# A change to a kernel

A Trainium2 kernel in Tile for eight cores. Each change is traced through the code before it is run; then its result is given, and at the end why.

## The inputs

From the reference program:

~~~python
D_MODEL = 1024
BATCH = 1
SEQ = 2048
DEPTH = 1
CHUNK = 64
N_PREV_CHUNKS = 8
BAND = N_PREV_CHUNKS + 1
D_MIX = D_MODEL
HEAD_DIM = 64
ATTN_WIDTH = D_MIX // 2
N_ATTN_HEADS = ATTN_WIDTH // HEAD_DIM
CONV_WIDTH = D_MIX // 4
CONV_K = 3
POOL_WIDTH = D_MIX - ATTN_WIDTH - CONV_WIDTH
POOL_WINDOWS = (2, 4, 8, 16)
N_POOL_GROUPS = len(POOL_WINDOWS)
POOL_GROUP = POOL_WIDTH // N_POOL_GROUPS
REL_CLIP = 128
D_IN = 3 * ATTN_WIDTH + 3 * CONV_WIDTH + POOL_WIDTH
D_FF = 4 * D_MODEL
EPS = 1e-6
NEG_INF = -1e30
kernel_name = "hybrid_chunked_attn_conv_pool_trunk"
_drawn_inputs = setup_float32
def setup_float32(seed: int = 0) -> dict:
    key = jax.random.key(0)
    ks = jax.random.split(key, 13)
    f32 = jnp.float32
    L = DEPTH
    x = jax.random.normal(ks[0], (BATCH, SEQ, D_MODEL), f32)
    norm1_g = 1.0 + 0.05 * jax.random.normal(ks[1], (L, D_MODEL), f32)
    w_in = jax.random.normal(ks[2], (L, D_MODEL, D_IN), f32) * D_MODEL ** -0.5
    q_norm_g = 1.0 + 0.05 * jax.random.normal(ks[3], (L, HEAD_DIM), f32)
    k_norm_g = 1.0 + 0.05 * jax.random.normal(ks[4], (L, HEAD_DIM), f32)
    rel_bias = 0.1 * jax.random.normal(ks[5], (L, N_ATTN_HEADS, 2 * REL_CLIP + 1), f32)
    conv_w = jax.random.normal(ks[6], (L, CONV_K, CONV_WIDTH), f32) * CONV_K ** -0.5
    pool_w = jax.random.normal(ks[7], (L, N_POOL_GROUPS, POOL_GROUP, POOL_GROUP), f32) * POOL_GROUP ** -0.5
    pool_scale = 0.5 + 0.1 * jax.random.normal(ks[8], (L, POOL_WIDTH), f32)
    w_out = jax.random.normal(ks[9], (L, D_MIX, D_MODEL), f32) * D_MIX ** -0.5
    norm2_g = 1.0 + 0.05 * jax.random.normal(ks[10], (L, D_MODEL), f32)
    w_mlp1 = jax.random.normal(ks[11], (L, D_MODEL, D_FF), f32) * D_MODEL ** -0.5
    w_mlp2 = jax.random.normal(ks[12], (L, D_FF, D_MODEL), f32) * D_FF ** -0.5
    return {"x": x, "norm1_g": norm1_g, "w_in": w_in, "q_norm_g": q_norm_g,
            "k_norm_g": k_norm_g, "rel_bias": rel_bias, "conv_w": conv_w,
            "pool_w": pool_w, "pool_scale": pool_scale, "w_out": w_out,
            "norm2_g": norm2_g, "w_mlp1": w_mlp1, "w_mlp2": w_mlp2}
def setup_float32(seed=0):
    import zlib
    import numpy as np
    out = dict(_drawn_inputs(seed))
    spreads = {}
    factors = {'q_norm_g': 8.0, 'k_norm_g': 8.0, 'rel_bias': 8.0}
    for name, (base, spread) in spreads.items():
        noise = np.random.default_rng([zlib.crc32(name.encode()), seed]).standard_normal(out[name].shape)
        drawn = base * np.exp(spread * noise) if base else spread * noise
        out[name] = __import__('jax').numpy.asarray(drawn.astype(out[name].dtype))
    for name, factor in factors.items():
        out[name] = (out[name] * factor).astype(out[name].dtype)
    return out
def setup_inputs():
    return {k: jnp.asarray(v).astype(jnp.bfloat16) for k, v in setup_float32(0).items()}
~~~

## The kernel

This version passes the check below.

~~~python
from contextlib import ExitStack
import numpy as np
import concourse.bass as bass
import concourse.tile as tile
from concourse import mybir
from concourse.libnrt import (
    PhysicalAddress,
    get_dma_mask_from_physical,
    logical_to_physical_core_id,
)
from concourse.masks import make_identity
BF = mybir.dt.bfloat16
F32 = mybir.dt.float32
ACT = mybir.ActivationFunctionType
ALU = mybir.AluOpType
POOL = mybir.EngineType.Pool
NCORE = 8
S = 2048
D = 1024
T = S // NCORE
NH = 8
DFF = 4096
EPS = 1e-6
NEG = -1e30
GROUPS = [list(range(8))]
def input_shard_spec():
    return {"x": (None, ("core_a", "core_b", "hbm"), None)}
def core_table():
    tab = np.zeros((NCORE, 128, 36), np.float32)
    tab[:, :, 0:32] = 1.0
    for t in range(2):
        for half in range(2):
            w = (2, 4, 8, 16)[2 * t + half]
            for pos in range(16):
                tab[0, 64 * half : 64 * half + 64, t * 16 + pos] = w / min(pos + 1, w)
    for r in range(NCORE):
        for hb in range(4):
            tab[r, :, 32 + hb] = 0.0 if 2 * r + hb >= 4 else NEG
    return tab
def routes(arm):
    rank = arm.logical % NCORE
    base = arm.logical - rank
    def to(q):
        dst = logical_to_physical_core_id(base + q, arm.node_id_4, trn_type="TRN2")
        return PhysicalAddress.from_phys(dst), get_dma_mask_from_physical(arm.pa.phys, dst)
    def lanes(q):
        src = logical_to_physical_core_id(base + q, arm.node_id_4, trn_type="TRN2")
        return get_dma_mask_from_physical(src, arm.pa.phys).bit_count()
    return rank, to, lanes
def kernel(tc, ins, outs):
    nc = tc.nc
    V, A, G, PE, SP = nc.vector, nc.scalar, nc.gpsimd, nc.tensor, nc.sync
    x_d = ins["x"][0]
    w_in, w_out = ins["w_in"][0], ins["w_out"][0]
    w1, w2 = ins["w_mlp1"][0], ins["w_mlp2"][0]
    out_d = outs[0][0]
    table = nc.inline_tensor(core_table(), name="core_table")
    with ExitStack() as es:
        const = es.enter_context(tc.tile_pool(name="const", bufs=1))
        wp = es.enter_context(tc.tile_pool(name="wp", bufs=11))
        act = es.enter_context(tc.tile_pool(name="act", bufs=1))
        tmp = es.enter_context(tc.tile_pool(name="tmp", bufs=2))
        psum = es.enter_context(
            tc.tile_pool(name="psum", bufs=1, space=bass.MemoryType.PSUM)
        )
        dram = es.enter_context(
            tc.tile_pool(name="dram", bufs=1, space=bass.MemoryType.DRAM)
        )
        es.enter_context(
            tc.manual_schedule(
                engines={
                    mybir.EngineType.PE, mybir.EngineType.Activation,
                    mybir.EngineType.DVE, POOL,
                }
            )
        )
        def mm_tile():
            return psum.tile([128, 512], F32, tag="mm", bufs=2, name="mm")
        def s_tile():
            return psum.tile([128, 1024], F32, tag="S", bufs=2, name="sps")
        def pt_tile():
            return psum.tile([128, 8, 128], BF, tag="PT", bufs=2, name="ptp")
        def pt32_tile():
            return psum.tile([128, 512], F32, tag="PT", bufs=2, name="pt32")
        xs = act.tile([128, 2, D], BF, name="xs")
        for t in range(2):
            SP.dma_start(out=xs[:, t, :], in_=x_d[t * 128 : (t + 1) * 128, :])
        loads = []
        def behind(dma, ins, why):
            tc.add_manual_dep(
                dma.ins, ins.ins.name,
                mybir.DependencyInfo(
                    mybir.DependencyClass.Sync, mybir.DependencyReason.DATA
                ),
                reason=why,
            )
        def load(dma):
            if len(loads) >= 3:
                behind(dma, loads[-3], "a short DMA queue for small transfers")
            loads.append(dma)
            return dma
        def win_chunk(w, c, name):
            t = wp.tile([128, 8, 256], BF, tag="w", name=name)
            return t, load(SP.dma_start(
                out=t[:],
                in_=w[:, c * 256 : (c + 1) * 256].rearrange("(k p) c -> p k c", p=128),
            ))
        def wide_chunk(w, c, kh, name):
            t = wp.tile([128, 4, 512], BF, tag="w", name=name)
            return t, load(SP.dma_start(
                out=t[:],
                in_=w[kh * 512 : (kh + 1) * 512, c * 512 : (c + 1) * 512].rearrange(
                    "(k p) c -> p k c", p=128
                ),
            ))
        cst = const.tile([32, 128], BF, name="cst")
        C_G1, C_G2, C_CW, C_PS = 0, 8, 16, 22
        V.memset(cst[:].bitcast(F32), 0.0)
        A.dma_start(
            out=cst[0:8, :], in_=ins["norm1_g"][0].rearrange("(k p) -> k p", p=128)
        )
        rb = const.tile([8, 257], BF, name="rb")
        A.dma_start(out=rb[:], in_=ins["rel_bias"][0])
        wide = {}
        for c in (1, 2, 0):
            for kh in range(2):
                wide[c, kh] = wide_chunk(w_in, c, kh, "win")[0]
        win = {}
        for c in (7, 9):
            win[c] = win_chunk(w_in, c, "win")[0]
        epst = const.tile([128, 2], F32, name="epst")
        V.memset(epst[:], EPS)
        warm = const.tile([128, 512], BF, name="warm")
        V.memset(warm[:].bitcast(F32), 0.0)
        A.activation(out=epst[:, 1:2], in_=epst[:, 0:1], func=ACT.Sqrt)
        ident = const.tile([128, 128], BF, name="ident")
        make_identity(nc, ident[:])
        for _ in range(6):
            ps = mm_tile()
            PE.matmul(ps[:], lhsT=warm[:, 0:128], rhs=warm[:], start=True, stop=True)
        rv = const.tile([8, 384], BF, name="rv")
        V.memset(rv[:, 383:384], 0.0)
        V.tensor_copy(out=rv[:, 0:127], in_=rb[:, 256:257].to_broadcast([8, 127]))
        V.tensor_copy(out=rv[:, 127:383], in_=rb[:, 256:0:-1])
        rvd = dram.tile([8, 384], BF, name="rvd")
        rap = rvd[:]
        rev = const.tile([128, 8, 256], BF, name="rev")
        G.dma_start(out=rvd[:], in_=rv[:])
        pid = nc.gpsimd.partition_id()
        tab = const.tile([128, 36], F32, name="tab")
        G.dma_start(
            out=tab[:],
            in_=table[bass.ds(pid, 1), :, :].rearrange("o p c -> (o p) c"),
        )
        kHalo = act.tile([128, 2, 4, 256], BF, name="kHalo")
        vh = act.tile([128, 2, 2, 512], BF, name="vh")
        uzh = act.tile([128, 36], F32, name="uzh")
        G.memset(kHalo[:].bitcast(F32), 0.0)
        G.memset(vh[:].bitcast(F32), 0.0)
        G.memset(uzh[:], 0.0)
        col1 = tc.collective(
            replica_groups=GROUPS, sems=3, alternate_barrier_sems=True,
            shared_outs=[kHalo[:], vh[:], uzh[:]],
        )
        c1 = col1.__enter__()
        cT = const.tile([128, 32], F32, name="cT")
        hT = act.tile([128, 8, T], BF, name="hT")
        ctp = mm_tile()
        PE.matmul(ctp[:, 0:8], lhsT=cst[0:8, :], rhs=ident[0:8, 0:8], start=True, stop=True)
        V.tensor_copy(out=cT[:, 0:8], in_=ctp[:, 0:8])
        ss = act.tile([128, 2], F32, name="ss")
        for t in range(2):
            junk = tmp.tile([128, D], BF, name="junk", bufs=1)
            A.activation(
                out=junk[:], in_=xs[:, t, :], func=ACT.Square, accum_out=ss[:, t : t + 1]
            )
            for kh in range(2):
                tp = pt_tile()
                for k in range(4):
                    kk = 4 * kh + k
                    PE.transpose(
                        tp[:, k, :], xs[:, t, kk * 128 : (kk + 1) * 128], ident[:]
                    )
                V.tensor_tensor(
                    out=hT[:, 4 * kh : 4 * kh + 4, t * 128 : (t + 1) * 128],
                    in0=tp[:, 0:4, :],
                    in1=cT[:, 4 * kh : 4 * kh + 4].unsqueeze(2).to_broadcast([128, 4, 128]),
                    op=ALU.mult,
                )
        rbc = const.tile([128, 8, 1], BF, name="rbc")
        A.dma_start(
            out=rbc[:],
            in_=ins["rel_bias"][0][:, 256:257].partition_broadcast(128),
        )
        gqk = const.tile([128, 2, 64], BF, name="gqk")
        for i, name in enumerate(("q_norm_g", "k_norm_g")):
            A.dma_start(out=gqk[:, i, :], in_=ins[name][0].partition_broadcast(128))
        A.dma_start(
            out=cst[8:16, :], in_=ins["norm2_g"][0].rearrange("(k p) -> k p", p=128)
        )
        A.dma_start(
            out=cst[16:22, :], in_=ins["conv_w"][0].rearrange("i (k p) -> (i k) p", p=128)
        )
        A.dma_start(
            out=cst[22:24, :], in_=ins["pool_scale"][0].rearrange("(k p) -> k p", p=128)
        )
        A.dma_start(
            out=rev[:],
            in_=bass.AP(rap.tensor, rap.offset, [[1, 128], [384, 8], [1, 256]]),
        )
        for _ in range(2):
            ps = mm_tile()
            PE.matmul(ps[:], lhsT=warm[:, 0:128], rhs=warm[:], start=True, stop=True)
        ms = act.tile([128, 2], F32, name="ms")
        V.tensor_scalar(
            out=ms[:], in0=ss[:], scalar1=1.0 / D, scalar2=EPS, op0=ALU.mult, op1=ALU.add
        )
        ems = act.tile([128, 2], F32, name="ems")
        V.tensor_scalar(out=ems[:], in0=ms[:], scalar1=EPS, scalar2=None, op0=ALU.mult)
        rp = act.tile([128, 2, 2], F32, name="rp")
        V.reciprocal(out=rp[:, 0, :], in_=ms[:])
        A.activation(out=rp[:, 1, :], in_=rp[:, 0, :], func=ACT.Sqrt)
        qz = act.tile([128, 2, 4, 256], BF, name="qz")
        V.memset(qz[0:64, 1].bitcast(F32), 0.0)
        V.memset(qz[64:128, 0].bitcast(F32), 0.0)
        ones = const.tile([128, 128], BF, name="ones")
        V.memset(ones[:], 1.0)
        bt = act.tile([128, 2, 8, 640], BF, tag="bt_ft", name="bt")
        def two(ap):
            return ap.rearrange("p (a t) -> p a t", a=2)
        iw = const.tile([128, 2], F32, name="iw")
        for t in range(2):
            for hf in range(2):
                V.memset(
                    iw[64 * hf : 64 * hf + 64, t : t + 1], 1.0 / (2, 4, 8, 16)[2 * t + hf]
                )
        G.tensor_tensor(
            out=two(tab[:, 0:32]), in0=two(tab[:, 0:32]),
            in1=iw[:].unsqueeze(2).to_broadcast([128, 2, 16]), op=ALU.mult,
        )
        flip = const.tile([128, 128], BF, name="flip")
        G.memset(flip[:], 0.0)
        G.affine_select(
            out=flip[:], in_=flip[:], compare_op=ALU.not_equal, fill=1.0, base=-127,
            pattern=[[1, 128]], channel_multiplier=1,
        )
        pw = const.tile([128, 2, 128], BF, name="pw")
        G.memset(pw[:].bitcast(F32), 0.0)
        for hf in range(2):
            lo = 64 * hf
            G.dma_start(
                out=pw[lo : lo + 64, :, lo : lo + 64],
                in_=ins["pool_w"][0].rearrange("(a b) c d -> b c a d", b=2)[hf],
            )
        mk = const.tile([128, 2, 384], BF, name="mk")
        for t in range(2):
            G.tensor_copy(
                out=mk[:, t, :].rearrange("p (b j) -> p b j", b=3),
                in_=tab[:, 32 + t : 35 + t].unsqueeze(2).to_broadcast([128, 3, 128]),
            )
            G.memset(mk[64:128, t, 0:64], NEG)
        G.memset(rev[64:128, :, 192:256], NEG)
        def rows_proj(dst, t, c, ks=range(8)):
            for k in ks:
                PE.matmul(
                    dst, lhsT=hT[:, k, t * 128 : (t + 1) * 128],
                    rhs=wide[c, k // 4][:, k % 4, :], start=(k == 0), stop=(k == 7),
                )
        def heads(ap):
            return ap.rearrange("p (h c) -> p h c", h=8)
        def head_sq(ps):
            sq = tmp.tile([128, 512], F32, tag="sq", name="sq")
            A.activation(out=sq[:], in_=ps, func=ACT.Square)
            return sq
        def head_norm(ps, t, gain, sq, between=lambda: None):
            src = ps
            if gain is not None:
                gp = tmp.tile([128, 512], F32, name="gp")
                V.tensor_tensor(
                    out=heads(gp[:]), in0=heads(ps),
                    in1=gain[:].to_broadcast([128, 8, 64]), op=ALU.mult,
                )
                src = gp[:]
            hs = tmp.tile([128, 8], F32, name="hs")
            V.tensor_reduce(
                out=hs[:], in_=heads(sq[:]), axis=mybir.AxisListType.X, op=ALU.add
            )
            V.tensor_scalar(
                out=hs[:], in0=hs[:], scalar1=1.0 / 64, scalar2=ems[:, t : t + 1],
                op0=ALU.mult, op1=ALU.add,
            )
            hi = tmp.tile([128, 8], F32, name="hi")
            V.reciprocal(out=hi[:], in_=hs[:])
            between()
            hr = tmp.tile([128, 8, 1], F32, name="hr")
            A.activation(out=hr[:, :, 0], in_=hi[:], func=ACT.Sqrt)
            nm = tmp.tile([128, 512], BF, name="nm")
            V.tensor_tensor(
                out=heads(nm[:]), in0=heads(src), in1=hr[:].to_broadcast([128, 8, 64]),
                op=ALU.mult,
            )
            return nm
        def flip4(nm):
            tp = pt_tile()
            for e in range(4):
                PE.transpose(tp[:, e, :], nm[:, e * 128 : (e + 1) * 128], ident[:])
            return tp
        kT = act.tile([128, 4, 256], BF, name="kT")
        vN = act.tile([128, 2, 512], BF, name="vN")
        kn = []
        kps = [s_tile() for _ in range(2)]
        for ks in (range(4), range(4, 8)):
            for t in range(2):
                rows_proj(kps[t][:, 0:512], t, 1, ks)
        for t in range(2):
            ps = kps[t]
            kn.append(head_norm(ps[:, 0:512], t, None, head_sq(ps[:, 0:512])))
        vps = [mm_tile() for _ in range(2)]
        def k_T(t):
            tp = flip4(kn[t])
            A.copy(out=kT[:, :, t * 128 : (t + 1) * 128], in_=tp[:, 0:4, :])
        def v_out(t):
            V.tensor_scalar(
                out=vN[:, t, :], in0=vps[t][:], scalar1=rp[:, 1, t : t + 1], scalar2=None,
                op0=ALU.mult,
            )
        rows_proj(vps[0][:], 0, 2)
        v_out(0)
        rows_proj(vps[1][:], 1, 2, range(4))
        k_T(0)
        rows_proj(vps[1][:], 1, 2, range(4, 8))
        qps = [s_tile()]
        rows_proj(qps[0][:, 0:512], 0, 0, range(2))
        k_T(1)
        v_out(1)
        def halo_send(dst, src, sem):
            for arm in tc.SwitchCoreId([POOL], n=256):
                rank, to, lanes = routes(arm)
                for step in (1, 2):
                    if rank + step < NCORE:
                        pa, mask = to(rank + step)
                        c1.remote_dma(
                            dst[:, 2 - step], src[:], remote_sem=sem,
                            pid=pa.pnc, routing_id=pa.rid, dma_engine_mask=mask,
                        )
                if rank == NCORE - 1 and dst is kHalo:
                    c1.wait_entry_barrier(synchronizes=[kHalo[:]])
        def halo_wait(dst, sem):
            for arm in tc.SwitchCoreId([POOL], n=256):
                rank, to, lanes = routes(arm)
                n = sum(lanes(rank - s) for s in (1, 2) if rank >= s)
                if n:
                    c1.wait_inc(sem, n, acquire=[dst[:]])
        rps = act.tile([128, 2, 4], BF, name="rps")
        rpf = rp[:].rearrange("p a t -> p (a t)")
        V.tensor_copy(out=rps[:, 0, :], in_=rpf)
        V.tensor_tensor(out=rps[:, 1, :], in0=rpf, in1=rps[:, 0, :], op=ALU.subtract)
        halo_send(kHalo, kT, c1.sems[0])
        dg = act.tile([128, 2, 4, 128], BF, name="dg")
        for part in range(2):
            G.tensor_tensor(
                out=dg[:, part], in0=ident[:].unsqueeze(1).to_broadcast([128, 4, 128]),
                in1=rps[:, part, :].unsqueeze(2).to_broadcast([128, 4, 128]), op=ALU.mult,
            )
        gq = const.tile([128, 1, 64], F32, name="gq")
        V.scalar_tensor_tensor(
            out=gq[:, 0, :], in0=gqk[:, 0, :], scalar=0.125, in1=gqk[:, 1, :],
            op0=ALU.mult, op1=ALU.mult,
        )
        rbf = const.tile([128, 8], F32, name="rbf")
        V.tensor_copy(out=rbf[:], in_=rbc[:, :, 0])
        def bt0_far(h):
            return V.tensor_scalar(
                out=bt[:, 0, h, 0:384], in0=mk[:, 0, :], scalar1=rbf[:, h : h + 1],
                scalar2=None, op0=ALU.add,
            )
        def bt1_far(h0, h1):
            G.tensor_tensor(
                out=bt[:, 1, h0:h1, 0:384],
                in0=mk[:, 1:2, :].to_broadcast([128, h1 - h0, 384]),
                in1=rbc[:, h0:h1].to_broadcast([128, h1 - h0, 384]), op=ALU.add,
            )
        bt1_far(0, 4)
        halo_wait(kHalo, c1.sems[0])
        halo_send(vh, vN, c1.sems[2])
        bt1_far(4, 8)
        for h in range(6):
            far = bt0_far(h)
        for c in (8, 6):
            win[c], d_ = win_chunk(w_in, c, "win")
            behind(d_, far, "weights behind the K exchange")
        def bias_near(i):
            ps = pt32_tile()
            PE.matmul(
                ps[:], lhsT=flip[:],
                rhs=rev[:, 2 * i : 2 * i + 2, :].rearrange("p h j -> p (h j)"),
                start=True, stop=True,
            )
            A.copy(
                out=bt[:, 1, 2 * i : 2 * i + 2, 384:640],
                in_=ps[:].rearrange("p (h j) -> p h j", h=2),
            )
        Rb = act.tile([128, 2, 256], F32, name="Rb")
        def norm_cols():
            ctp = mm_tile()
            PE.matmul(
                ctp[:, 0:24], lhsT=cst[0:32, :], rhs=ident[0:32, 8:32], start=True, stop=True
            )
            A.copy(out=cT[:, 8:32], in_=ctp[:, 0:24])
        def norm_rows():
            msp = mm_tile()
            for part in range(2):
                PE.matmul(
                    msp[:], lhsT=ones[:], rhs=dg[:, part].rearrange("p a t -> p (a t)"),
                    start=(part == 0), stop=(part == 1),
                )
            A.copy(out=Rb[:].rearrange("p a t -> p (a t)"), in_=msp[:])
        qn = []
        for t in range(2):
            if t:
                qps.append(s_tile())
            rows_proj(qps[t][:, 0:512], t, 0, range(0 if t else 2, 8))
            qsq = head_sq(qps[t][:, 0:512])
            for i in (2 * t, 2 * t + 1):
                bias_near(i)
            if t == 0:
                norm_cols()
                qn.append(head_norm(qps[0][:, 0:512], 0, gq, qsq, lambda: bt0_far(6)))
        norm_rows()
        def q_T(t):
            tp = flip4(qn[t])
            for hf in range(2):
                lo, hi = 64 * hf, 64 * hf + 64
                A.copy(
                    out=qz[lo:hi, hf, :, t * 128 : (t + 1) * 128], in_=tp[lo:hi, 0:4, :]
                )
        halo_wait(vh, c1.sems[2])
        mixT = act.tile([128, 8, T], BF, name="mixT")
        r2b = Rb[:, 0:1, :].to_broadcast([128, 2, 256])
        r1b = Rb[:, 1:2, :].to_broadcast([128, 2, 256])
        gcs = act.tile([128, 512], F32, name="gcs")
        gbs = act.tile([128, 512], F32, name="gbs")
        zt = act.tile([128, 2, 2 + T], F32, name="zt")
        ut = act.tile([128, 2, 16 + T], F32, name="ut")
        uzo = act.tile([128, 36], F32, name="uzo")
        conv_y = act.tile([128, 2, T], F32, name="conv_y")
        gts = {}
        def gate_mm(c, ns):
            if 0 in ns:
                gts[c] = gts[{6: 9, 8: 7}[c]] if c in (6, 8) else mm_tile()
            gps = gts[c]
            for n in ns:
                j, k = n // 8, n % 8
                PE.matmul(
                    gps[:, j * 256 : (j + 1) * 256],
                    lhsT=win[c][:, k, j * 128 : (j + 1) * 128], rhs=hT[:, k, :],
                    start=(k == 0), stop=(k == 7),
                )
        def gate7_out():
            V.tensor_tensor(out=two(gcs[:]), in0=two(gts[7][:]), in1=r2b, op=ALU.mult)
        def gate8_out():
            V.tensor_tensor(
                out=zt[:, :, 2:], in0=two(gts[8][:]), in1=two(gcs[:]), op=ALU.mult
            )
        def gate9_out():
            V.tensor_tensor(out=ut[:, :, 16:], in0=two(gts[9][:]), in1=r1b, op=ALU.mult)
            V.tensor_copy(out=two(uzo[:, 0:32]), in_=ut[:, :, T : T + 16])
        def uz_tail():
            V.tensor_copy(out=two(uzo[:, 32:36]), in_=zt[:, :, T : T + 2])
        def gate6_out():
            V.tensor_tensor(out=two(gbs[:]), in0=two(gts[6][:]), in1=r1b, op=ALU.mult)
        def conv(j, lo, hi):
            cw = lambda i: cT[:, C_CW + 2 * i + j : C_CW + 2 * i + j + 1]
            ya = tmp.tile([128, T], F32, name="cva")
            V.tensor_scalar(
                out=ya[:, lo:hi], in0=zt[:, j, lo:hi], scalar1=cw(0), scalar2=None,
                op0=ALU.mult,
            )
            for i, yb in ((1, tmp.tile([128, T], F32, name="cvb")), (2, conv_y[:, j])):
                V.scalar_tensor_tensor(
                    out=yb[:, lo:hi], in0=zt[:, j, lo + i : hi + i], scalar=cw(i),
                    in1=ya[:, lo:hi], op0=ALU.mult, op1=ALU.add,
                )
                ya = yb
        def uz_send():
            for arm in tc.SwitchCoreId([POOL], n=256):
                rank, to, lanes = routes(arm)
                if rank + 1 < NCORE:
                    pa, mask = to(rank + 1)
                    c1.remote_dma(
                        uzh[:], uzo[:], remote_sem=c1.sems[1],
                        pid=pa.pnc, routing_id=pa.rid, dma_engine_mask=mask,
                    )
        def uz_wait():
            for arm in tc.SwitchCoreId([POOL], n=256):
                rank, to, lanes = routes(arm)
                if rank >= 1:
                    c1.wait_inc(c1.sems[1], lanes(rank - 1), acquire=[uzh[:]])
            col1.__exit__(None, None, None)
        gate_mm(7, range(8))
        near = []
        def first_unit():
            V.tensor_copy(out=bt[:, 0, :, 512:640], in_=bt[:, 1, :, 512:640])
            near.append(
                V.tensor_scalar(
                    out=bt[:, 0, :, 384:512], in0=bt[:, 1, :, 384:512],
                    scalar1=tab[:, 35:36], scalar2=None, op0=ALU.add,
                )
            )
            bt0_far(7)
            q_T(0)
            gate_mm(7, range(8, 16))
            scores(0)
            gate_mm(9, range(2))
            scores(1)
            row_max(0)
            row_max(1)
        def halo_in():
            G.tensor_copy(out=zt[:, :, 0:2], in_=two(uzh[:, 32:36]))
            G.tensor_copy(out=ut[:, :, 0:16], in_=two(uzh[:, 0:32]))
        pl_m = act.tile([128, 2, T], BF, name="pl_m")
        pl_ps = {}
        def pool_part(j):
            lo, hi = 32, 16 + T
            n = hi - lo
            w0 = (2, 8)[j]
            cur, off, s = ut[:, j, lo - 16 : hi], 0, 1
            while s < w0:
                nxt = tmp.tile([128, 16 + n], F32, name=f"pl{s}", bufs=1)
                G.tensor_tensor(
                    out=nxt[:, off + s :], in0=cur[:, off + s :],
                    in1=cur[:, off : 16 + n - s], op=ALU.add,
                )
                off += s
                s *= 2
                cur = nxt[:, :]
            big = tmp.tile([128, n], F32, name="plb", bufs=1)
            G.tensor_copy(out=big[0:64, :], in_=cur[0:64, 16:])
            G.tensor_tensor(
                out=big[64:128, :], in0=cur[64:128, 16:],
                in1=cur[64:128, 16 - s : 16 + n - s], op=ALU.add,
            )
            G.tensor_tensor(
                out=big[:], in0=big[:], in1=iw[:, j : j + 1].to_broadcast([128, n]),
                op=ALU.mult,
            )
            G.tensor_tensor(
                out=pl_m[:, j, 16:], in0=big[:], in1=ut[:, j, lo:hi], op=ALU.subtract
            )
        def pool_head():
            s1 = tmp.tile([128, 2, 32], F32, name="hs1", bufs=1)
            G.tensor_tensor(
                out=s1[:, :, 1:], in0=ut[:, :, 1:32], in1=ut[:, :, 0:31], op=ALU.add
            )
            s2 = tmp.tile([128, 32], F32, name="hs2", bufs=1)
            G.tensor_tensor(
                out=s2[:, 3:], in0=s1[:, 1, 3:], in1=s1[:, 1, 1:30], op=ALU.add
            )
            s4 = tmp.tile([128, 32], F32, name="hs4", bufs=1)
            G.tensor_tensor(out=s4[:, 7:], in0=s2[:, 7:], in1=s2[:, 3:28], op=ALU.add)
            big = tmp.tile([128, 2, 16], F32, name="hsb", bufs=1)
            for j, (cur, w) in enumerate(((s1[:, 0, :], 2), (s4[:], 8))):
                G.tensor_copy(out=big[0:64, j, :], in_=cur[0:64, 16:])
                G.tensor_tensor(
                    out=big[64:128, j, :], in0=cur[64:128, 16:],
                    in1=cur[64:128, 16 - w : 32 - w], op=ALU.add,
                )
            G.tensor_tensor(out=big[:], in0=big[:], in1=two(tab[:, 0:32]), op=ALU.mult)
            G.tensor_tensor(
                out=pl_m[:, :, 0:16], in0=big[:], in1=ut[:, :, 16:32], op=ALU.subtract
            )
        def pool_mm(j):
            if j == 0:
                pl_ps[0] = pt32_tile()
            PE.matmul(
                pl_ps[0][:, j * T : (j + 1) * T], lhsT=pw[:, j, :], rhs=pl_m[:, j, :],
                start=True, stop=True,
            )
        def pool_out():
            V.tensor_tensor(
                out=mixT[:, 6:8, :], in0=two(pl_ps[0][:]),
                in1=cT[:, C_PS : C_PS + 2].unsqueeze(2).to_broadcast([128, 2, T]),
                op=ALU.mult,
            )
        def conv_pool_engine(j):
            terms = []
            for i in range(3):
                p = tmp.tile([128, T - 2], F32, name=f"ch{i}", bufs=1)
                col = C_CW + 2 * i + j
                G.tensor_tensor(
                    out=p[:], in0=zt[:, j, 2 + i : T + i],
                    in1=cT[:, col : col + 1].to_broadcast([128, T - 2]), op=ALU.mult,
                )
                terms.append(p)
            G.tensor_tensor(out=terms[1][:], in0=terms[1][:], in1=terms[0][:], op=ALU.add)
            G.tensor_tensor(
                out=conv_y[:, j, 2:], in0=terms[2][:], in1=terms[1][:], op=ALU.add
            )
        def conv_head():
            terms = []
            for i in range(3):
                p = tmp.tile([128, 2, 2], F32, name=f"hc{i}", bufs=1)
                col = C_CW + 2 * i
                G.tensor_tensor(
                    out=p[:], in0=zt[:, :, i : i + 2],
                    in1=cT[:, col : col + 2].unsqueeze(2).to_broadcast([128, 2, 2]),
                    op=ALU.mult,
                )
                terms.append(p)
            G.tensor_tensor(out=terms[1][:], in0=terms[1][:], in1=terms[0][:], op=ALU.add)
            G.tensor_tensor(
                out=conv_y[:, :, 0:2], in0=terms[2][:], in1=terms[1][:], op=ALU.add
            )
        def conv_gate(j):
            G.tensor_tensor(
                out=mixT[:, 4 + j, :], in0=conv_y[:, j, :], in1=gbs[:, j * T : (j + 1) * T],
                op=ALU.mult,
            )
        x1 = act.tile([128, 2, D], F32, name="x1")
        h2T = act.tile([128, 8, T], BF, name="h2T")
        ss2 = act.tile([128, 2], F32, name="ss2")
        ops = {}
        def out_mm(t, c2, steps, tile=mm_tile):
            if (t, c2) not in ops:
                ops[t, c2] = tile()
            for i in steps:
                e = (0, 1, 2, 3, 6, 7, 4, 5)[i] if t == 0 else (4 + i) % 8
                PE.matmul(
                    ops[t, c2][:, 0:512], lhsT=mixT[:, e, t * 128 : (t + 1) * 128],
                    rhs=wide[3 + c2, e // 4][:, e % 4, :], start=(i == 0), stop=(i == 7),
                )
        def out_res(t, c2):
            half = slice(c2 * 512, (c2 + 1) * 512)
            xb = tmp.tile([128, 512], BF, name="x1b", bufs=3)
            V.tensor_tensor(
                out=xb[:], in0=ops[t, c2][:, 0:512], in1=xs[:, t, half], op=ALU.add
            )
            A.copy(out=x1[:, t, half], in_=ops[t, c2][:, 0:512])
            return xb
        def residual(t, c2):
            half = slice(c2 * 512, (c2 + 1) * 512)
            G.tensor_tensor(
                out=x1[:, t, half], in0=x1[:, t, half], in1=xs[:, t, half], op=ALU.add
            )
        def to_h2T(t, c2, xb):
            tp = pt_tile()
            for k in range(4):
                PE.transpose(tp[:, k, :], xb[:, k * 128 : (k + 1) * 128], ident[:])
            g0 = C_G2 + 4 * c2
            V.tensor_tensor(
                out=h2T[:, 4 * c2 : 4 * c2 + 4, t * 128 : (t + 1) * 128], in0=tp[:, 0:4, :],
                in1=cT[:, g0 : g0 + 4].unsqueeze(2).to_broadcast([128, 4, 128]),
                op=ALU.mult,
            )
        def sumsq2(t):
            junk = tmp.tile([128, D], BF, name="junk", bufs=1)
            A.activation(
                out=junk[:], in_=x1[:, t, :], func=ACT.Square, accum_out=ss2[:, t : t + 1]
            )
        def k_slice(hp, b):
            if b < 4:
                return kHalo[:, b // 2, hp, (b % 2) * 128 : (b % 2 + 1) * 128]
            return kT[:, hp, (b - 4) * 128 : (b - 3) * 128]
        def v_slice(h, b):
            if b < 4:
                return vh[:, b // 2, b % 2, h * 64 : h * 64 + 64]
            return vN[:, b - 4, h * 64 : h * 64 + 64]
        units = [(t, h) for t in range(2) for h in range(NH)]
        NU = len(units)
        ssum = [tmp.tile([128, 8], F32, name=f"ssum{t}", bufs=1) for t in range(2)]
        sps, prs, tps, pTs, oacc, yas = {}, {}, {}, {}, {}, {}
        def scores(i):
            t, h = units[i]
            hp, hf = h // 2, h % 2
            sps[i] = s_tile()
            for b in (4, 3, 2, 1, 0):
                PE.matmul(
                    sps[i][:, b * 128 : (b + 1) * 128],
                    lhsT=qz[:, hf, hp, t * 128 : (t + 1) * 128],
                    rhs=k_slice(hp, t + b), start=True, stop=True,
                )
        sbs = {}
        def row_max(i):
            t, h = units[i]
            sb = tmp.tile([128, 640], F32, name="sb", bufs=2)
            nmx = tmp.tile([128, 1], F32, name="nmx", bufs=4)
            V.tensor_tensor_reduce(
                out=sb[:], in0=sps[i][:, 0:640], in1=bt[:, t, h, :], scale=-1.0,
                scalar=3.0e38, op0=ALU.add, op1=ALU.min, accum_out=nmx[:],
            )
            sbs[i] = sb, nmx
        def exps(i):
            t, h = units[i]
            sb, nmx = sbs[i]
            prs[i] = tmp.tile([128, 640], BF, name="pr", bufs=3)
            A.activation(
                out=prs[i][:], in_=sb[:], func=ACT.Exp, scale=-1.0, bias=nmx[:],
                accum_out=ssum[t][:, h : h + 1],
            )
        def transposes(i):
            tps[i] = pt_tile()
            for b in range(5):
                PE.transpose(
                    tps[i][:, b, :], prs[i][:, b * 128 : (b + 1) * 128], ident[:]
                )
        def copies(i):
            pTs[i] = tmp.tile([128, 5, 128], BF, name="pT", bufs=5)
            if i in (0, 2, 4, 6, 7, 8, 10, 12, 13, 15):
                V.tensor_copy(out=pTs[i][:], in_=tps[i][:, 0:5, :])
            else:
                A.copy(out=pTs[i][:], in_=tps[i][:, 0:5, :])
        def pv(i):
            t, h = units[i]
            if h == 0:
                oacc[t] = gts[7]
            for b in range(5):
                PE.matmul(
                    oacc[t][:, h * 64 : h * 64 + 64], lhsT=pTs[i][:, b, :],
                    rhs=v_slice(h, t + b), start=(b == 0), stop=(b == 4),
                )
        def y_scale(t, h0, h1):
            n = h1 - h0
            rs = tmp.tile([128, n, 1], F32, name=f"rs{n}")
            V.reciprocal(out=rs[:, :, 0], in_=ssum[t][:, h0:h1])
            ya = yas[t, h0] = tmp.tile([128, n * 64], BF, name=f"ya{n}")
            V.tensor_tensor(
                out=ya[:].rearrange("p (h c) -> p h c", h=n),
                in0=oacc[t][:, h0 * 64 : h1 * 64].rearrange("p (h c) -> p h c", h=n),
                in1=rs[:].to_broadcast([128, n, 64]), op=ALU.mult,
            )
        def y_T(t, h0, h1):
            n = (h1 - h0) // 2
            tp = pt_tile()
            for e in range(n):
                PE.transpose(
                    tp[:, e, :], yas[t, h0][:, e * 128 : (e + 1) * 128], ident[:]
                )
            A.copy(
                out=mixT[:, h0 // 2 : h0 // 2 + n, t * 128 : (t + 1) * 128],
                in_=tp[:, 0:n, :],
            )
        xb = {}
        fill = {0: (9, range(2, 9)), 1: (9, range(9, 16))}
        cuts = (0, 6, 11, 16)
        fill.update({2 + i: (8, range(cuts[i], cuts[i + 1])) for i in range(3)})
        cuts6 = (0, 2, 2, 4, 5, 6, 7, 8, 10, 12, 14, 16)
        fill.update({5 + i: (6, range(cuts6[i], cuts6[i + 1])) for i in range(11)})
        qn.append(head_norm(qps[1][:, 0:512], 1, gq, qsq, first_unit))
        kv_done = near[0]
        A.activation(out=epst[:, 1:2], in_=epst[:, 0:1], func=ACT.Exp)
        def after_kv(dma):
            behind(dma, kv_done, "weights behind the K and V exchange")
        for c in range(2):
            for kh in range(2):
                wide[3 + c, kh], d_ = wide_chunk(w_out, c, kh, "wo")
                after_kv(d_)
        w1c = []
        for c in range(16):
            t_, d_ = win_chunk(w1, c, "w1c")
            after_kv(d_)
            w1c.append(t_)
        w2c = {}
        for dh in range(2):
            for c in range(8):
                w2c[dh, c] = wide_chunk(w2, dh, c, "w2c")[0]
        for i in range(NU + 4):
            if 1 < i < NU:
                row_max(i)
            if 3 <= i < NU + 3:
                copies(i - 3)
            if i == 15:
                y_scale(0, 0, 8)
            if i == 0:
                gate7_out()
            if i == 3:
                gate9_out()
                pool_part(0)
                pool_part(1)
            if i == 5:
                gate8_out()
                uz_tail()
                uz_send()
                conv_pool_engine(1)
                uz_wait()
                halo_in()
                conv_head()
                pool_head()
            if i == 16:
                gate6_out()
                conv_gate(1)
                pool_out()
                conv(0, 2, T)
                conv_gate(0)
            if i == 17:
                y_scale(1, 0, 4)
            if i < NU:
                exps(i)
            if 2 <= i < NU + 2:
                transposes(i - 2)
            if i in fill:
                gate_mm(*fill[i])
            if i == 4:
                q_T(1)
            if i == 15:
                pool_mm(0)
                pool_mm(1)
                pv(8)
            if i == 16:
                y_T(0, 0, 8)
                pv(9)
                pv(10)
                pv(11)
            if i == 17:
                out_mm(0, 0, range(4), s_tile)
                pv(12)
                pv(13)
            if i == 18:
                y_T(1, 0, 4)
                out_mm(0, 1, range(4), s_tile)
                pv(14)
            if i == 19:
                out_mm(0, 0, range(4, 8))
                xb[0, 0] = out_res(0, 0)
                pv(15)
                y_scale(1, 4, 8)
                out_mm(0, 1, range(4, 8))
                y_T(1, 4, 8)
            if 5 <= i < 13:
                pv(i - 5)
            if i + 2 < NU:
                scores(i + 2)
        to_h2T(0, 0, xb[0, 0])
        xb[0, 1] = out_res(0, 1)
        out_mm(1, 0, range(6))
        out_mm(1, 1, range(6), s_tile)
        to_h2T(0, 1, xb[0, 1])
        out_mm(1, 0, (6, 7))
        xb[1, 0] = out_res(1, 0)
        out_mm(1, 1, (6, 7))
        xb[1, 1] = out_res(1, 1)
        for t in range(2):
            for c2 in range(2):
                residual(t, c2)
        fT = act.tile([128, 32, T], BF, tag="bt_ft", name="fT")
        def m1(dst, c, t0, n):
            for j in range(2):
                for k in range(8):
                    PE.matmul(
                        dst[:, j * 256 + t0 : j * 256 + t0 + n],
                        lhsT=w1c[c][:, k, j * 128 : (j + 1) * 128],
                        rhs=h2T[:, k, t0 : t0 + n],
                        start=(k == 0), stop=(k == 7),
                    )
        def m1_out(src, c):
            rl = tmp.tile([128, 512], F32, tag="sq", name="rl")
            A.activation(out=rl[:], in_=src, func=ACT.Relu)
            return V.tensor_tensor(
                out=fT[:, 2 * c : 2 * c + 2, :].rearrange("p a t -> p (a t)"),
                in0=rl[:], in1=rl[:], op=ALU.mult,
            )
        first = [s_tile(), mm_tile(), s_tile()]
        m1(first[0], 0, 0, 128)
        to_h2T(1, 0, xb[1, 0])
        m1(first[1], 1, 0, 128)
        to_h2T(1, 1, xb[1, 1])
        m1(first[2], 2, 0, 128)
        for c in range(3):
            m1(first[c], c, 128, 128)
            m1_out(first[c][:, 0:512], c)
        for t in range(2):
            sumsq2(t)
        inv2 = act.tile([128, 2], F32, name="inv2")
        V.tensor_scalar(
            out=inv2[:], in0=ss2[:], scalar1=1.0 / D, scalar2=EPS, op0=ALU.mult, op1=ALU.add
        )
        V.reciprocal(out=inv2[:], in_=inv2[:])
        for c in range(3, 16):
            ps = mm_tile()
            m1(ps, c, 0, 256)
            m1_out(ps[:], c)
        NP = 6
        gath = [
            act.tile([128, 7, (512, 512, 512, 256, 128, 128)[i]], BF, name=f"gath{i}")
            for i in range(NP)
        ]
        for g in gath:
            G.memset(g[:].bitcast(F32), 0.0)
        col2 = tc.collective(
            replica_groups=GROUPS, sems=NP, alternate_barrier_sems=True, shared_outs=[g[:] for g in gath]
        )
        c2 = col2.__enter__()
        pieces = [(0, 0, 0, 512), (1, 0, 0, 512), (0, 1, 0, 512), (1, 1, 0, 256),
                  (1, 1, 256, 128), (1, 1, 384, 128)]
        for i, (t, dh, c0, n) in enumerate(pieces):
            ps = mm_tile()
            for f in range(32):
                PE.matmul(
                    ps[:, 0:n], lhsT=fT[:, f, t * 128 : (t + 1) * 128],
                    rhs=w2c[dh, f // 4][:, f % 4, c0 : c0 + n],
                    start=(f == 0), stop=(f == 31),
                )
            col = dh * 512 + c0
            yo = act.tile([128, n], BF, name=f"yo{i}")
            V.scalar_tensor_tensor(
                out=yo[:], in0=ps[:, 0:n], scalar=inv2[:, t : t + 1],
                in1=x1[:, t, col : col + n], op0=ALU.mult, op1=ALU.add,
            )
            for arm in tc.SwitchCoreId([POOL], n=256):
                rank, to, lanes = routes(arm)
                if rank:
                    pa, mask = to(0)
                    c2.remote_dma(
                        gath[i][:, rank - 1, :], yo[:], remote_sem=c2.sems[i],
                        pid=pa.pnc, routing_id=pa.rid, dma_engine_mask=mask,
                    )
                else:
                    if i == 0:
                        c2.wait_entry_barrier(synchronizes=[gath[0][:]])
                    c2.wait_inc(
                        c2.sems[i], sum(lanes(r) for r in range(1, NCORE)),
                        acquire=[gath[i][:]],
                    )
            SP.dma_start(out=out_d[t * 128 : (t + 1) * 128, col : col + n], in_=yo[:])
            SP.dma_start(
                out=out_d.rearrange("(r a p) c -> a p r c", a=2, p=128)[
                    t, :, 1:8, col : col + n
                ],
                in_=gath[i][:],
            )
        col2.__exit__(None, None, None)
~~~

## The check

Each version is built for the chip and then run in the instruction-level simulator with its race detector on. The run must end, and the outputs must be finite and agree with the reference within bounds. A version can fail by a data race, a semaphore race, a deadlock, NaN or inf, wrong values, a read of memory that it has not written, or a refusal by the build. The simulator fills memory that was never written with NaN and refuses most reads of bytes that still belong to an earlier tile. Tile gives a tile its slot at its first write; tiles of one tag take their slots in the order in which the code first writes them, while other ready work may be reordered; a deadlock over slots is found when the kernel is built.

## Change 1, to the kernel above

~~~diff
--- before.py
+++ after.py
@@ -743,7 +743,7 @@
         fill = {0: (9, range(2, 9)), 1: (9, range(9, 16))}
         cuts = (0, 6, 11, 16)
         fill.update({2 + i: (8, range(cuts[i], cuts[i + 1])) for i in range(3)})
-        cuts6 = (0, 2, 2, 4, 5, 6, 7, 8, 10, 12, 14, 16)
+        cuts6 = (0, 3, 3, 5, 7, 8, 10, 11, 12, 13, 14, 16)
         fill.update({5 + i: (6, range(cuts6[i], cuts6[i + 1])) for i in range(11)})
         qn.append(head_norm(qps[1][:, 0:512], 1, gq, qsq, first_unit))
         kv_done = near[0]
@@ -768,7 +768,7 @@
                 row_max(i)
             if 3 <= i < NU + 3:
                 copies(i - 3)
-            if i == 15:
+            if i == 14:
                 y_scale(0, 0, 8)
             if i == 0:
                 gate7_out()
@@ -802,25 +802,25 @@
             if i == 4:
                 q_T(1)
             if i == 15:
+                y_T(0, 0, 8)
+                pv(8)
+                pv(9)
                 pool_mm(0)
                 pool_mm(1)
-                pv(8)
+                pv(10)
             if i == 16:
-                y_T(0, 0, 8)
-                pv(9)
-                pv(10)
+                out_mm(0, 0, range(4), s_tile)
                 pv(11)
             if i == 17:
-                out_mm(0, 0, range(4), s_tile)
+                out_mm(0, 1, range(4), s_tile)
                 pv(12)
                 pv(13)
             if i == 18:
                 y_T(1, 0, 4)
-                out_mm(0, 1, range(4), s_tile)
+                out_mm(0, 0, range(4, 8))
+                xb[0, 0] = out_res(0, 0)
                 pv(14)
             if i == 19:
-                out_mm(0, 0, range(4, 8))
-                xb[0, 0] = out_res(0, 0)
                 pv(15)
                 y_scale(1, 4, 8)
                 out_mm(0, 1, range(4, 8))
~~~

### Trace

1. The hunks in order.
- `cuts6` changes to `(0, 3, 3, 5, 7, 8, 10, 11, 12, 13, 14, 16)`: the spread of the chunk 6 gate matmuls over i = 5..15, into `gts[6]`, which is `gts[9]` (tag mm).
- `y_scale(0, 0, 8)` moves from i=15 to i=14 (V; reads `oacc[0]` = `gts[7]`, `ssum[0]`).
- i=15: `y_T(0, 0, 8)`, `pv(8)`, `pv(9)`, then `pool_mm`, `pv(10)` (tag PT, `pTs`, `mixT[:, 0:4]`).
- i=16: `out_mm(0, 0, range(4), s_tile)`, `pv(11)` (tag S).
- i=17: `out_mm(0, 1, range(4), s_tile)`, `pv(12)`, `pv(13)`.
- i=18: `y_T(1, 0, 4)`, the rest of `out_mm(0, 0)`, `out_res(0, 0)`, `pv(14)`. At i=19 those two calls are gone.

2. Does `cuts6` still cover n = 0..15 once each? i=5 gives 0-2, i=6 nothing, i=7 3-4, i=8 5-6, i=9 7, i=10 8-9, i=11 10, i=12 11, i=13 12, i=14 13, i=15 14-15. At i=5 `0 in ns` holds, so `gts[6]` is set before the empty range at i=6 looks it up. `gate9_out` read this bank at i=3. The j=1 start at n=8 clears the bank's bits, but the j=0 group ended at n=7; the PSUM page of the Trainium skill says bits are cleared, not data. `gate6_out` reads at i=16, after n=15.

3. Is `oacc[0]` complete at i=14? `if 5 <= i < 13: pv(i - 5)` puts `pv(7)` at i=12; its `copies(7)` was at i=10 and `exps(7)` at i=7. The next writer of that bank is `pv(8)` at i=15, traced after `y_scale`, so the write waits for that read. This is a tracked tile, hence no bank conflict. `yas[0, 0]` exists before `y_T` reads it.

4. Tag PT has two slots, so the new order could block. First writes are now tps[12] (i=14), tps[13] and the `y_T` tile (i=15), the pool tile (i=15), tps[14] (i=16), tps[15] (i=17), the `y_T(1, 0, 4)` tile (i=18).
- The `y_T` tile needs tps[12] released: `copies(12)` is on V early in i=15, and its pT slot came from `pv(7)`.
- The pool tile needs either the `y_T` tile, released by its `A.copy` behind `exps(15)`, or tps[13], released by `copies(13)` on V at i=16.
- tps[14] takes the other one of these.
- tps[15] needs `copies(14)` on A at i=17 or `pool_out` on V at i=16.

5. Can `copies(13)` wait on something behind `pool_mm`? pT has `bufs=5`, so pTs[13] needs pTs[8], freed by `pv(8)`. PE now runs `pv(8)` before `pool_mm`, so there is no cycle. pTs[14] needs `pv(9)`, also before `pool_mm`. pTs[15] (i=18) needs `pv(10)`, just behind it; `pool_mm` waits only for G's `pl_m` and a PT slot, and neither needs `copies(15)`. G's chain ends in `pool_head`, traced at i=5; it needs the neighbour's `uz_send`, itself issued at i=5. `pool_out` follows `gate6_out`, whose matmuls precede `pool_mm` on PE. No cycle here.

6. Data for the early `pv`s: `copies(9)`, `copies(10)` and `copies(11)` are at i=12, 13, 14, before `pv(9)`, `pv(10)` (i=15) and `pv(11)` (i=16). `y_scale(1, 0, 4)` at i=17 reads heads 0-3, units 8-11, all issued by i=16. `pv(12)` needs `copies(12)`; `pv(13)` needs `copies(13)` at i=16. `pv(14)` at i=18 has `copies(14)` from i=17, and `pv(15)` is at i=19.

7. Tag S: the last scores are `scores(15)` at i=13. `ops[0, 0]` at i=16 takes the slot freed by `row_max(14)`, and `ops[0, 1]` at i=17 that of `row_max(15)`. Two open groups lie in separate two-bank tiles, so neither start clears the other's bits. The first four steps read e = 0..3 for t=0, written by the `A.copy` of `y_T(0, 0, 8)` at i=15.

8. Steps 4..7 of `out_mm(0, 0)`, now i=18, read e = 6, 7, 4, 5. `pool_out` writes 6 and 7; `conv_gate(1)` and `conv_gate(0)` write 5 and 4, all traced at i=16. `out_res(0, 0)` on V waits for PE, which first needs `y_T(1, 0, 4)`; its `y_scale` is earlier on V at i=17, and `copies(15)` precedes both at i=18. The tail's `to_h2T(0, 0, xb[0, 0])` finds the key, and the x1b tag has three slots. After the loop, `out_mm(1, 0)` takes an mm slot freed by `gate6_out`, and `out_mm(1, 1)` an S slot freed by `out_res(0, 0)`.

9. Semaphores, halos, shapes and operand kinds are untouched. The riskiest new access is the PT allocation around `y_T(0, 0, 8)` and `pool_mm` at i=15; it is closed by `pv(8)` standing before `pool_mm` and by the `A.copy` in `y_T`. No fault was found, so a pass is forecast.

Verdict before the run: it passes the check (chance of passing: 90 in 100).

### Result

The version passed the check.

## Why change 1 passed

A near version deadlocked:

~~~text
concourse.bass_interp.DeadlockException: Deadlock detected!
Tile pT_2765 (needed by I-2766, InstTensorCopy from kernel.py::709) is waiting for a slot of tag 'pT' (without tag= or offset=, a tile's tag is its name) of pool 'tmp' (bufs=5); all of that tag's slots are held by pT_2641, pT_2666, pT_2691, pT_2711, pT_2729.
Tile ptp_2744 (needed by I-2745, InstMatmult from kernel.py::735) is waiting for a slot of tag 'PT' of pool 'psum' (bufs=2); all of that tag's slots are held by pt32_2741, ptp_2733.
[cut]
~~~

From that version to this one:

~~~diff
--- before.py
+++ after.py
@@ -803,9 +803,9 @@
                 q_T(1)
             if i == 15:
-                pool_mm(0)
-                pool_mm(1)
                 y_T(0, 0, 8)
                 pv(8)
                 pv(9)
+                pool_mm(0)
+                pool_mm(1)
                 pv(10)
             if i == 16:
~~~

The version could most easily have broken at i=15, where `y_T(0, 0, 8)` and the pool tile both want one of the two PT slots while `tps[13]` is held. Pool `tmp` gives `pT` five slots, so `copies(13)` on V cannot write `pTs[13]` until `pv(8)` has read `pTs[8]`.

In this version `y_T` takes the slot of `tps[12]`, freed by `copies(12)` on V at i=15. Then `pv(8)` and `pv(9)` stand on PE before `pool_mm(0)`, so `copies(13)` can run and free a PT slot. The pool tile may also take `y_T`'s slot after its `A.copy`.

The near version put both `pool_mm` calls first. Its message fits: `ptp_2744`, the `y_T` tile (line 735 is its `PE.transpose`, eight lines above `fill` at 743), waits while `pt32_2741` (pool) and `ptp_2733` (`tps[13]`, the PT tile first written before it) hold PT. `ptp_2733` is freed by `copies(13)`, which waits as `pT_2765`. Its five blockers are the five `pT` tiles before it, `pTs[8]` to `pTs[12]`, and `pv(8)` sits behind `y_T` on PE. `pt32_2741` is freed by `pool_out`, behind `copies(13)` on V. That closes the cycle.

The rule, from the code's `bufs` and the message: between `transposes(13)` and `pv(8)` PE has one PT slot besides that of `tps[13]`, so a tile whose release stands behind `copies(13)`, as the pool tile's does, must not be followed there by another PT tile; `y_T`'s tile, released on A, may be. The build found that cycle, so nothing of that version reached a chip.

The trace in hindsight. The forecast was right, by the real cause. Steps 4 and 5 decided it: the PT order, then "PE now runs `pv(8)` before `pool_mm`, so there is no cycle", which is the very order that the near version lacked.

Step 5 is false in "`pool_mm` waits only for G's `pl_m` and a PT slot": it also reads `pw[:, j, :]`, filled by `G.memset` and two `G.dma_start` transfers issued before the loop. The verdict does not change.

The recounts hold: `cuts6` covers 0 to 15 once, `pTs[13]`, `pTs[14]` and `pTs[15]` need `pv(8)`, `pv(9)` and `pv(10)`, and `y_scale` at i=14 follows `pv(7)` at i=12. The pass settles the slot doubts for the build and simulator; a chip run is not run.

To carry over. When calls on an in-order engine are reordered and they take tiles of a small tag, list that tag's holders at each first write. Check that at least one slot's holder has a release that does not wait on an instruction now placed behind that write.
